# A change to a kernel

A Trainium2 kernel in Tile for eight cores. Each change is traced through the code before it is run; then its result is given, and at the end why.

## The inputs

From the reference program:

~~~python
D_MODEL = 1024
BATCH = 1
SEQ = 1024
DEPTH = 1
GLA_HEADS = 4
GLA_DK = D_MODEL // 2
GLA_DV = D_MODEL
GLA_HK = GLA_DK // GLA_HEADS
GLA_HV = GLA_DV // GLA_HEADS
GLA_RANK = 16
GLA_TAU = 16.0
GLA_CHUNK = 64
SB_HEADS = 8
SB_WIDTH = D_MODEL
SB_HD = SB_WIDTH // SB_HEADS
SB_BLOCK = 128
N_BRANCH = 2
EPS = 1e-6
SPLIT_SIZES = [GLA_DK, GLA_DK, GLA_DV, GLA_DV, GLA_RANK,
               SB_WIDTH, SB_WIDTH, SB_WIDTH, SB_WIDTH, N_BRANCH * D_MODEL]
SPLIT_IDX = [int(v) for v in np.cumsum(SPLIT_SIZES)[:-1]]
IN_COLS = int(sum(SPLIT_SIZES))
kernel_name = "gla_stickbreaking_gated_hybrid"
_drawn_inputs = setup_float32
def setup_float32(seed: int = 0) -> dict:
    key = jax.random.key(0)
    ks = jax.random.split(key, 12)
    f = jnp.float32
    x = jax.random.normal(ks[0], (BATCH, SEQ, D_MODEL), f)
    norm_g = 1.0 + 0.02 * jax.random.normal(ks[1], (D_MODEL,), f)
    w_in = jax.random.normal(ks[2], (D_MODEL, IN_COLS), f) * D_MODEL ** -0.5
    w_dec_up = jax.random.normal(ks[3], (GLA_RANK, GLA_DK), f) * GLA_RANK ** -0.5
    b_dec = 0.1 * jax.random.normal(ks[4], (GLA_DK,), f)
    gla_norm_g = 1.0 + 0.02 * jax.random.normal(ks[5], (GLA_HV,), f)
    w_pa = jax.random.normal(ks[6], (GLA_DV, D_MODEL), f) * GLA_DV ** -0.5
    w_pb = jax.random.normal(ks[7], (SB_WIDTH, D_MODEL), f) * SB_WIDTH ** -0.5
    b_gate = 0.01 * jax.random.normal(ks[8], (N_BRANCH * D_MODEL,), f)
    w_o = jax.random.normal(ks[9], (D_MODEL, D_MODEL), f) * D_MODEL ** -0.5
    final_g = 1.0 + 0.02 * jax.random.normal(ks[10], (D_MODEL,), f)
    return {"x": x, "norm_g": norm_g, "w_in": w_in, "w_dec_up": w_dec_up, "b_dec": b_dec,
            "gla_norm_g": gla_norm_g, "w_pa": w_pa, "w_pb": w_pb, "b_gate": b_gate,
            "w_o": w_o, "final_g": final_g}
def setup_float32(seed=0):
    import zlib
    import numpy as np
    out = dict(_drawn_inputs(seed))
    spreads = {}
    factors = {'norm_g': 3.724, 'b_dec': 4.247, 'gla_norm_g': 23.771, 'b_gate': 27.805, 'final_g': 8.518}
    for name, (base, spread) in spreads.items():
        noise = np.random.default_rng([zlib.crc32(name.encode()), seed]).standard_normal(out[name].shape)
        drawn = base * np.exp(spread * noise) if base else spread * noise
        out[name] = __import__('jax').numpy.asarray(drawn.astype(out[name].dtype))
    for name, factor in factors.items():
        out[name] = (out[name] * factor).astype(out[name].dtype)
    return out
def setup_inputs():
    return {k: jnp.asarray(v).astype(jnp.bfloat16) for k, v in setup_float32(0).items()}
~~~

## The kernel

This version passes the check below.

~~~python
import contextlib
import math
import numpy as np
import concourse.bass as bass
import concourse.tile as tile
from concourse import mybir
from concourse.libnrt import PhysicalAddress, get_dma_mask_from_physical, logical_to_physical_core_id
AF = mybir.ActivationFunctionType
ALU = mybir.AluOpType
BF = mybir.dt.bfloat16
F32 = mybir.dt.float32
EPS = 1e-6
GROUPS = [list(range(8))]
def input_shard_spec():
    return {}
def rev(ap):
    dims = [list(d) for d in ap.ap]
    step, n = dims[-1]
    dims[-1] = [-step, n]
    return bass.AP(ap.tensor, ap.offset + step * (n - 1), dims)
def engines_for(src, dsts, n):
    used = {}
    load = [0] * 16
    order = sorted(dsts, key=lambda d: bin(get_dma_mask_from_physical(src, d)).count("1"))
    for d in order:
        legal = [e for e in range(16) if get_dma_mask_from_physical(src, d) >> e & 1]
        pick = sorted(legal, key=lambda e: (load[e], e))[:n]
        for e in pick:
            load[e] += 1
        used[d] = sum(1 << e for e in pick)
    return used
def kernel(tc, ins, outs):
    nc = tc.nc
    x, w_in = ins["x"], ins["w_in"]
    out = outs[0]
    x2d = x[0]
    OFF_GQ, OFF_GV, OFF_GG, OFF_RK = 0, 1024, 2048, 3072
    OFF_SQ, OFF_SK, OFF_SV, OFF_SG, OFF_M = 3088, 4112, 5136, 6160, 7184
    SC = 128.0 ** -0.5
    def wcols(start, n):
        return w_in[:, bass.ds(start, n)].rearrange("(k p) c -> p k c", p=128)
    with (
        tc.sbuf_pool(name="const", bufs=1) as cp,
        tc.sbuf_pool(name="work", bufs=2) as wk,
        tc.psum_pool(name="ps", bufs=1) as ps,
        contextlib.ExitStack() as es,
    ):
        xall = cp.tile([128, 8, 1024], BF, name="xall", tag="big")
        wsq = cp.tile([128, 8, 128], BF, name="wsq", tag="wsq")
        wsk = cp.tile([128, 8, 128], BF, name="wsk", tag="wsk")
        wsg = cp.tile([128, 8, 128], BF, name="wsg", tag="wsg")
        wgx = cp.tile([128, 8, 128], BF, name="wgx", tag="wgx")
        wgg = cp.tile([128, 8, 128], BF, name="wgg", tag="wgg")
        wn = cp.tile([128, 8, 256], BF, name="wn")
        wrk = cp.tile([128, 8, 16], BF, name="wrk")
        wma = cp.tile([128, 8, 1024], BF, name="wma", tag="wma")
        wmb = cp.tile([128, 8, 1024], BF, name="wmb")
        wpa = cp.tile([128, 8, 1024], BF, name="wpa")
        wpb = cp.tile([128, 8, 1024], BF, name="wpb")
        gn8 = cp.tile([8, 128], BF, name="gn8")
        gng = cp.tile([128, 1], BF, name="gng")
        bgate = cp.tile([128, 16], BF, name="bgate")
        fg = cp.tile([128, 1024], BF, name="fg")
        wdec = cp.tile([17, 128], BF, name="wdec")
        xown = cp.tile([128, 1024], BF, name="xown")
        u = cp.tile([128, 8, 1024], BF, name="u")
        nat = cp.tile([128, 8, 256], BF, name="nat")
        gx = cp.tile([128, 1024], BF, name="gx", tag="gx")
        gx2 = cp.tile([128, 2, 1024], BF, name="gx2")
        rgla = cp.tile([128, 8, 129], BF, name="rgla")
        rsb = cp.tile([128, 8, 128], BF, name="rsb")
        es.enter_context(tc.manual_schedule(engines={
            mybir.EngineType.SP, mybir.EngineType.PE, mybir.EngineType.Activation, mybir.EngineType.DVE, mybir.EngineType.Pool}))
        nc.scalar.preload_act_table_set("natural_log_exp_and_others")
        def ld(out_, in_):
            nc.sync.dma_start(out=out_, in_=in_)
        for k in range(8):
            nc.sync.dma_start_transpose(out=xall[:, k, :], in_=x2d[:, k * 128:(k + 1) * 128])
        nc.gpsimd.dma_start(out=gn8[:], in_=ins["norm_g"][:].rearrange("(k p) -> k p", p=128))
        ident = cp.tile([128, 128], BF, name="ident")
        nc.gpsimd.memset(ident[:], 0.0)
        nc.gpsimd.affine_select(out=ident[:], in_=ident[:], compare_op=ALU.not_equal, fill=1.0,
                                base=0, pattern=[[-1, 128]], channel_multiplier=1)
        pp, pa = nc.gpsimd.partition_id(), nc.scalar.partition_id()
        def wpart(eng, w, col, k0, k1):
            eng.dma_start(out=w[:, k0:k1, :], in_=w_in[k0 * 128:k1 * 128, bass.ds(col, 128)].rearrange("(k p) c -> p k c", p=128))
        def w3(eng, p, k0, k1):
            wpart(eng, wsq, p * 128 + OFF_SQ, k0, k1)
            wpart(eng, wsk, p * 128 + OFF_SK, k0, k1)
            wpart(eng, wgx, (p >> 1) * 128 + (p & 1) * 512 + OFF_GQ, k0, k1)
        w3(nc.scalar, pa, 0, 2)
        nc.scalar.dma_start(out=wrk[:], in_=wcols(OFF_RK, 16))
        w3(nc.gpsimd, pp, 2, 4)
        w3(nc.gpsimd, pp, 4, 8)
        pid = nc.partition_id(engines=[mybir.EngineType.SP, mybir.EngineType.Pool])
        hid = nc.s_assert_within(pid >> 1, 0, 3, skip_runtime_bounds_check_because="partition id is below 8")
        par = pid & 1
        table = np.zeros((2, 128, 2), np.float32)
        table[0, :, 0], table[0, :, 1] = -1.0 / 16, math.log(SC)
        table[1, :, 0], table[1, :, 1] = 1.0 / 16, 0.0
        esl = cp.tile([128, 2], F32, name="esl")
        ld(wdec[0:16, :], ins["w_dec_up"][:, bass.ds(hid * 128, 128)])
        ld(wdec[16:17, :], ins["b_dec"][bass.ds(hid * 128, 128)].unsqueeze(0))
        ld(wn[:, :, 0:128], wcols(pid * 128 + OFF_SV, 128))
        ld(wn[:, :, 128:256], wcols(pid * 128 + OFF_GV, 128))
        ld(esl[:], nc.inline_tensor(table, name="esltab")[bass.ds(par, 1)].rearrange("a p c -> (a p) c"))
        ld(wgg[:], wcols(pid * 128 + OFF_GG, 128))
        ld(wsg[:], wcols(pid * 128 + OFF_SG, 128))
        ld(gng[:], ins["gla_norm_g"][bass.ds(par * 128, 128)].unsqueeze(1))
        ld(bgate[:], ins["b_gate"][:].rearrange("(b p) -> p b", p=128))
        def big(dst, src2d, h):
            ld(dst[:, h * 2:h * 2 + 2, :], src2d[h * 256:h * 256 + 256, :].rearrange("(k p) c -> p k c", p=128))
        wm_a, wm_b = w_in[:, OFF_M:OFF_M + 1024], w_in[:, OFF_M + 1024:OFF_M + 2048]
        big(wma, wm_a, 0)
        cmask = cp.tile([128, 128], F32, name="cmask")
        zmask = cp.tile([128, 1024], BF, name="zmask")
        ones = cp.tile([128, 128], BF, name="ones")
        neghalf = cp.tile([128, 8], F32, name="neghalf")
        epsb = cp.tile([128, 1], F32, name="epsb")
        tri = cp.tile([128, 128], BF, name="tri")
        rkT = cp.tile([17, 1024], BF, name="rkT")
        nc.gpsimd.memset(ones[:], 1.0)
        nc.gpsimd.memset(epsb[:], EPS)
        nc.gpsimd.memset(rkT[:], 1.0)
        nc.gpsimd.memset(tri[:], 1.0)
        nc.gpsimd.affine_select(out=tri[:], in_=tri[:], compare_op=ALU.is_ge, fill=0.0,
                                base=0, pattern=[[1, 128]], channel_multiplier=-1)
        nc.gpsimd.memset(tri[0:64, 64:128], 0.0)
        nc.gpsimd.memset(zmask[:], 0.0)
        nc.gpsimd.affine_select(out=zmask[:, 896:1024], in_=zmask[:, 896:1024], compare_op=ALU.is_gt, fill=1.0,
                                base=0, pattern=[[-1, 128]], channel_multiplier=1)
        nc.gpsimd.memset(cmask[:], 1.0)
        nc.gpsimd.affine_select(out=cmask[:], in_=cmask[:], compare_op=ALU.is_ge, fill=0.0,
                                base=0, pattern=[[1, 128]], channel_multiplier=-1)
        nc.gpsimd.memset(neghalf[:], -0.5)
        def tile_ps(tag, bufs=None):
            return ps.tile([128, 512], F32, tag=tag, bufs=bufs or {"mm": 2, "z": 2, "tp": 1, "o": 1, "gg": 2}[tag], name=tag)
        def mm_ps():
            return tile_ps("mm", 2)
        def gg_ps():
            return tile_ps("gg", 2)
        yall = cp.tile([128, 8, 1024], BF, name="yall", tag="big")
        cc = es.enter_context(tc.collective(replica_groups=GROUPS, shared_outs=[gx2[:], rgla[:], rsb[:], yall[:]], sems=9))
        s_gx, s_gla, s_sb, *s_y = cc.sems
        warm = wk.tile([128, 512], BF, name="warm", tag="gl")
        nc.vector.memset(warm[:], 0.0)
        pw = tile_ps("tp", 1)
        for _ in range(6):
            nc.tensor.matmul(pw[:], lhsT=warm[:, 0:128], rhs=warm[:], start=True, stop=True)
        gnf = cp.tile([128, 8], F32, name="gnf")
        prk = gg_ps()
        pgn = ps.tile([128, 8], BF, tag="gg", bufs=2, name="pgn")
        nc.tensor.transpose(pgn[:], gn8[:], ident[0:8, 0:8])
        nc.tensor.matmul(pw[:], lhsT=warm[:, 0:128], rhs=warm[:], start=True, stop=True)
        nc.vector.tensor_copy(gnf[:], pgn[:])
        pq = [mm_ps() for g in range(2)]
        pk = [tile_ps("z") for g in range(2)]
        pgx = [tile_ps(t) for t in ("tp", "o")]
        sqs, accs = [], []
        def add_sq(k):
            if k == 0:
                accs.append(sqs[0])
                return
            an = wk.tile([128, 1024], BF, name="acc", tag="A", bufs=2)
            nc.vector.tensor_tensor(out=an[:], in0=accs[-1][:], in1=sqs[k][:], op=ALU.add)
            accs.append(an)
        qT = cp.tile([128, 1024], BF, name="qT")
        kT = cp.tile([128, 1024], BF, name="kT")
        def acc_mm(w, p, k):
            for g in range(2):
                nc.tensor.matmul(p[g][:], lhsT=w[:, k, :], rhs=u[:, k, g * 512:(g + 1) * 512],
                                 start=(k == 0), stop=(k == 7))
        def rank_mm(k):
            if k == 0:
                nc.tensor.matmul(prk[:, 0:128], lhsT=warm[:, 0:128], rhs=warm[:, 0:128], start=True, stop=False)
            for i in range(8):
                nc.tensor.matmul(prk[:, i * 16:(i + 1) * 16], lhsT=u[:, k, i * 128:(i + 1) * 128], rhs=wrk[:, k, :],
                                 start=False, stop=(k == 7 and i == 7))
        for k in range(8):
            sq = wk.tile([128, 1024], BF, name="sq", tag=("sm", "PB")[k % 2])
            nc.scalar.activation(out=sq[:], in_=xall[:, k, :], func=AF.Square)
            sqs.append(sq)
            for sl in ((slice(0, 512), slice(512, 1024)) if k == 0 else (slice(0, 1024),)):
                nc.vector.tensor_scalar(out=u[:, k, sl], in0=xall[:, k, sl], scalar1=gnf[:, k:k + 1], scalar2=None, op0=ALU.mult)
            if k > 0:
                add_sq(k - 1)
            acc_mm(wsq, pq, k)
            acc_mm(wsk, pk, k)
            if k > 0:
                acc_mm(wgx, pgx, k - 1)
            if k > 1:
                rank_mm(k - 2)
        def nat_mm(i, p, which=3):
            for j in [i] * (which & 1) + [i + 1] * (which >> 1):
                for k in range(8):
                    nc.tensor.matmul(p[:, (j - i) * 256:(j - i) * 256 + 256], lhsT=u[:, k, j * 128:(j + 1) * 128], rhs=wn[:, k, :],
                                     start=(k == 0), stop=(k == 7))
        def nat_ev(j, p, eng):
            pj = p[:, (j & 1) * 256:(j & 1) * 256 + 256]
            if eng is nc.vector:
                nc.vector.tensor_scalar(out=nat[:, j, :], in0=pj, scalar1=rcol[:, j:j + 1], scalar2=None, op0=ALU.mult)
            else:
                nc.scalar.activation(out=nat[:, j, :], in_=pj, func=AF.Copy, scale=rcol[:, j:j + 1])
        add_sq(7)
        acc = accs[-1]
        nc.vector.tensor_copy(qT[:, 0:512], pq[0][:])
        rcol = cp.tile([128, 8], F32, name="rcol")
        rbc = cp.tile([128, 1024], F32, name="rbc")
        rbl = cp.tile([128, 1024], F32, name="rbl", tag="f4")
        def pbb(g):
            pb = gg_ps()
            nc.tensor.matmul(pb[:], lhsT=ones[:], rhs=acc[:, g * 512:(g + 1) * 512], start=True, stop=True)
            sl = slice(g * 512, (g + 1) * 512)
            nc.scalar.activation(out=rbl[:, sl], in_=pb[:], func=AF.Ln, scale=1.0 / 1024, bias=epsb[:])
        rank_mm(6)
        rank_mm(7)
        pss = prk[:, 128:136]
        for i in range(8):
            nc.tensor.matmul(pss[:, i:i + 1], lhsT=acc[:, i * 128:(i + 1) * 128], rhs=ones[:, 0:1], start=True, stop=True)
        nc.scalar.activation(out=rcol[:], in_=pss, func=AF.Ln, scale=1.0 / 1024, bias=epsb[:])
        nc.scalar.activation(out=rcol[:], in_=rcol[:], func=AF.Exp, scale=-0.5)
        rkn = cp.tile([128, 8, 16], BF, name="rkn")
        nc.vector.tensor_tensor(out=rkn[:], in0=prk[:, 0:128].rearrange("p (a b) -> p a b", a=8),
                                in1=rcol[:].unsqueeze(2).to_broadcast([128, 8, 16]), op=ALU.mult)
        pbb(0)
        acc_mm(wgx, pgx, 7)
        nc.scalar.activation(out=qT[:, 512:1024], in_=pq[1][:], func=AF.Copy)
        pn0 = mm_ps()
        nat_mm(0, pn0, 1)
        pbb(1)
        for g in range(2):
            sl = slice(g * 512, (g + 1) * 512)
            nc.scalar.activation(out=rbc[:, sl], in_=rbl[:, sl], func=AF.Exp, scale=-0.5)
        nc.scalar.preload_act_table_set("softplus")
        rq = cp.tile([128, 2, 8], F32, name="rq")
        nc.gpsimd.tensor_scalar(out=rq[:, 1, :], in0=rcol[:], scalar1=-SC, scalar2=None, op0=ALU.mult)
        spb = cp.tile([128, 8, 128], BF, name="spb", tag="sp")
        tpr = ps.tile([128, 8, 128], BF, tag="gg", bufs=2, name="tpr")
        for i in range(8):
            nc.tensor.transpose(tpr[0:16, i, :], rkn[:, i, :], ident[:])
        for g in range(2):
            nc.vector.tensor_copy(rkT[0:16, g * 512:(g + 1) * 512], tpr[0:16, g * 4:g * 4 + 4, :].rearrange("p a b -> p (a b)"))
        nat_mm(0, pn0, 2)
        for g in range(2):
            pd = gg_ps()
            for c in range(4):
                i = g * 4 + c
                nc.tensor.matmul(pd[:, c * 128:(c + 1) * 128], lhsT=rkT[:, i * 128:(i + 1) * 128], rhs=wdec[:], start=True, stop=True)
            nc.scalar.activation(out=spb[:, g * 4:g * 4 + 4, :], in_=pd[:].rearrange("p (a b) -> p a b", a=4), func=AF.Softplus, scale=-1.0)
        nc.scalar.preload_act_table_set("natural_log_exp_and_others")
        pgs = wk.tile([128, 1024], F32, name="pgs", tag="sm")
        for g in range(2):
            sl = slice(g * 512, (g + 1) * 512)
            nc.vector.tensor_tensor(out=kT[:, sl], in0=pk[g][:], in1=rbc[:, sl], op=ALU.mult)
        for g in range(2):
            sl = slice(g * 512, (g + 1) * 512)
            nc.vector.tensor_tensor(out=pgs[:, sl], in0=pgx[g][:], in1=rbc[:, sl], op=ALU.mult)
        pn2 = mm_ps()
        nat_mm(2, pn2, 1)
        E = cp.tile([128, 1024], F32, name="E", tag="f4")
        Pl = cp.tile([128, 8, 2], F32, name="Pl")
        pbc = []
        for g in range(2):
            pb = gg_ps()
            for c in range(4):
                nc.tensor.matmul(pb[:, c * 128:(c + 1) * 128], lhsT=spb[:, g * 4 + c, :], rhs=tri[:], start=True, stop=True)
            pbc.append(pb)
        nat_ev(0, pn0, nc.vector)
        nat_ev(1, pn0, nc.vector)
        for g in range(2):
            sl = slice(g * 512, (g + 1) * 512)
            nc.scalar.activation(out=E[:, sl], in_=pbc[g][:], func=AF.Exp, scale=esl[:, 0:1], bias=esl[:, 1:2])
            nc.vector.tensor_tensor(out=gx[:, sl], in0=pgs[:, sl], in1=E[:, sl], op=ALU.mult)
        for g in range(2):
            nc.scalar.activation(out=Pl[:, g * 4:g * 4 + 4, :], in_=pbc[g][:].rearrange("p (a c b) -> p a c b", c=2, b=64)[:, :, :, 63],
                                 func=AF.Exp, scale=-1.0 / 16)
        nc.scalar.preload_act_table_set("sigmoid_and_others")
        Pe, Po = Pl[:, :, 0:1], Pl[:, :, 1:2]
        hown = cp.tile([128, 8, 128], BF, name="hown")
        own = bass.ds(pid * 128, 128)
        nc.gpsimd.tensor_tensor(out=hown[:], in0=u[:, :, own], in1=rbc[:, own].unsqueeze(1).to_broadcast([128, 8, 128]), op=ALU.mult)
        gngf = cp.tile([128, 1], F32, name="gngf")
        nc.gpsimd.tensor_copy(gngf[:], gng[:])
        bgf = cp.tile([128, 16], F32, name="bgf")
        nc.gpsimd.tensor_copy(bgf[:], bgate[:])
        PeP = cp.tile([128, 8], F32, name="PeP")
        nc.gpsimd.tensor_tensor(out=PeP[:], in0=Pl[:, :, 0], in1=Pl[:, :, 1], op=ALU.mult)
        def proj(w, g, tag="mm"):
            p = tile_ps(tag)
            for k in range(8):
                nc.tensor.matmul(p[:], lhsT=w[:, k, :], rhs=u[:, k, g * 512:(g + 1) * 512],
                                 start=(k == 0), stop=(k == 7))
            return p
        def send(*sends):
            for arm in tc.SwitchCoreId([mybir.EngineType.Pool], n=128):
                rank = arm.logical % 8
                base = arm.logical - rank
                for sem, items_of, n in sends:
                    items = items_of(rank)
                    if not items:
                        continue
                    phys = [logical_to_physical_core_id(base + d, arm.node_id_4, trn_type="TRN2") for d, _, _ in items]
                    masks = engines_for(int(arm) % 128, phys, n)
                    trs = []
                    for (d, o, i), ph in zip(items, phys):
                        pa = PhysicalAddress.from_phys(ph, node_id=arm.node_id_4)
                        trs.append(bass.RemoteDMATransfer(
                            dma_engine_mask=masks[ph], src=bass.Src(i),
                            dst=bass.Dst(o, rid=pa.rid, pnc=pa.pnc, write_sem=sem.sem)))
                    cc.remote_dma_fused(trs)
        send((s_gx, lambda r: [(r & 6, gx2[:, r & 1, :], gx[:]), (r | 1, gx2[:, r & 1, :], gx[:])], 8))
        cc.wait_inc(s_gx, 16, acquire=[gx2[:]], expected_ns=2500)
        def hold(t, after):
            nc.gpsimd.tensor_copy(t, after)
        hold(wma[0:1, 2, 0:1], gx[0:1, 1023:1024])
        for h in range(1, 4):
            big(wma, wm_a, h)
        for h in range(4):
            big(wmb, wm_b, h)
        for h in range(4):
            big(wpa, ins["w_pa"], h)
        sgg = cp.tile([128, 1024], BF, name="sgg")
        ssg = cp.tile([128, 1024], BF, name="ssg")
        def gate_raw(p):
            gr = wk.tile([128, 512], BF, name="gr", tag="gr")
            nc.scalar.activation(out=gr[:], in_=p[:], func=AF.Copy)
            return gr
        def gate_gl(gr, g, eng=nc.gpsimd):
            gl = wk.tile([128, 512], BF, name="gl", tag="gl")
            eng.tensor_tensor(out=gl[:], in0=gr[:], in1=rbc[:, g * 512:(g + 1) * 512], op=ALU.mult)
            return gl
        def gate_sig(gl):
            sgt = wk.tile([128, 512], BF, name="sgt", tag="sgt")
            nc.scalar.activation(out=sgt[:], in_=gl[:], func=AF.Sigmoid)
            return sgt
        def gate_mul(dst, g, gl, sgt, eng=nc.gpsimd):
            eng.tensor_tensor(out=dst[:, g * 512:(g + 1) * 512], in0=gl[:], in1=sgt[:], op=ALU.mult)
        fillers = []
        def fill(cols):
            while fillers and cols > 0:
                c, f = fillers.pop(0)
                f()
                cols -= c
        def fill_gate(w, dst, g):
            box = []
            def one(k):
                if k == 0:
                    box.append(mm_ps())
                nc.tensor.matmul(box[0][:], lhsT=w[:, k, :], rhs=u[:, k, g * 512:(g + 1) * 512],
                                 start=(k == 0), stop=(k == 7))
            def done():
                box.append(gate_gl(gate_raw(box[0]), g) if g else gate_gl(box[0], g, nc.vector))
            def done2():
                gate_mul(dst, g, box[1], gate_sig(box[1]), nc.vector)
            fillers.extend((512, lambda k=k: one(k)) for k in range(8))
            fillers.append((0, done))
            return done2
        def fill_rows(w, rhs, q, done):
            box = []
            def one(c):
                if c == 0:
                    box.append(mm_ps())
                blk = (q * 4 + c) & 7
                for k in range(8):
                    nc.tensor.matmul(box[0][:, c * 128:(c + 1) * 128], lhsT=w[:, k, blk * 128:(blk + 1) * 128],
                                     rhs=rhs[:, k, :], start=(k == 0), stop=(k == 7))
            fillers.extend((1024, lambda c=c: one(c)) for c in range(4))
            fillers.append((0, lambda: done(box[0], q)))
        osb = cp.tile([128, 8, 128], BF, name="osb")
        sbst = {}
        PBs = [wk.tile([128, 1025], F32, name="PB", tag="PB") for _ in range(2)]
        for t in PBs:
            nc.gpsimd.memset(t[:, 1024:1025], 1.0)
        def sb_z(i):
            L = (i + 1) * 128
            il = slice(i * 128, (i + 1) * 128)
            sm = wk.tile([128, 1024], F32, name="sm", tag="sm")
            for c0 in range(0, L, 512):
                c1 = min(L, c0 + 512)
                z = tile_ps("z", 2)
                nc.tensor.matmul(z[:, 0:c1 - c0], lhsT=qT[:, il], rhs=kT[:, c0:c1], start=True, stop=True)
                nc.scalar.activation(out=sm[:, c0:c1], in_=z[:, 0:c1 - c0], func=AF.Sigmoid, scale=rq[:, 1, i:i + 1])
            sbst[i] = sm
        def sb_scan(i):
            L = (i + 1) * 128
            sm = sbst[i]
            nc.vector.tensor_tensor_scan(out=rev(PBs[i % 2][:, 1024 - L:1024]), data0=rev(sm[:, 0:L]), data1=rev(zmask[:, 1024 - L:1024]),
                                         initial=1.0, op0=ALU.mult, op1=ALU.max)
        def sb_a(i, m):
            L = (i + 1) * 128
            PB = PBs[i % 2]
            A = wk.tile([128, 1024], BF, name="A", tag="A")
            if m:
                nc.gpsimd.tensor_tensor(out=A[:, L - m:L], in0=PB[:, 1025 - m:1025], in1=PB[:, 1024 - m:1024], op=ALU.subtract)
            if L > m:
                nc.vector.tensor_tensor(out=A[:, 0:L - m], in0=PB[:, 1025 - L:1025 - m], in1=PB[:, 1024 - L:1024 - m], op=ALU.subtract)
            sbst[i] = A
        def sb_t(i):
            A = sbst[i]
            tag = {0: "gg", 2: "gg", 6: "mm"}.get(i, "tp")
            ta = ps.tile([128, 8, 128], BF, tag=tag, bufs=1 if tag == "tp" else 2, name="tp")
            for j in range(i + 1):
                nc.tensor.transpose(ta[:, j, :], A[:, j * 128:(j + 1) * 128], ident[:])
            AT = wk.tile([128, 8, 128], BF, name="AT")
            nc.scalar.activation(out=AT[:, 0:i + 1, :], in_=ta[:, 0:i + 1, :], func=AF.Copy)
            sbst[i] = AT
        ob = {}
        def sb_av(i):
            AT = sbst[i]
            if i % 4 == 3:
                ob[i // 4] = tile_ps("o", 1) if i > 3 else gg_ps()
            po = ob[i // 4]
            c = (i % 4) * 128
            for j in range(i + 1):
                nc.tensor.matmul(po[:, c:c + 128], lhsT=nat[:, j, 0:128], rhs=AT[:, j, :], start=(j == 0), stop=(j == i))
        def sb_o(h):
            nc.vector.tensor_tensor(out=osb[:, h * 4:h * 4 + 4, :], in0=ob[h][:, 0:512].rearrange("p (a t) -> p a t", a=4),
                                    in1=ssg[:, h * 512:(h + 1) * 512].rearrange("p (a t) -> p a t", a=4), op=ALU.mult)
        kt = cp.tile([128, 8, 2, 64], BF, name="kt")
        q2 = cp.tile([128, 8, 2, 64], BF, name="q2")
        kd = cp.tile([128, 8, 2, 64], BF, name="kd")
        qe, ke = gx2[:, 0, :], gx2[:, 1, :]
        ke4 = ke.rearrange("p (a c b) -> p a c b", c=2, b=64)
        qe4 = qe.rearrange("p (a c b) -> p a c b", c=2, b=64)
        ktf = kt[:].rearrange("p a c b -> p (a c b)")
        kdf = kd[:].rearrange("p a c b -> p (a c b)")
        q2f = q2[:].rearrange("p a c b -> p (a c b)")
        ogla = cp.tile([128, 8, 129], BF, name="ogla")
        at = cp.tile([128, 1024], BF, name="at", tag="wsq")
        ktn = cp.tile([128, 7, 128], BF, name="ktn", tag="wsk")
        Sb = cp.tile([128, 7, 128], BF, name="Sb", tag="wgx")
        Sf = cp.tile([128, 7, 128], F32, name="Sf", tag="sp")
        osq = cp.tile([128, 1024], BF, name="osq", tag="gx")
        hs = [slice(0, 4), slice(4, 8)]
        def gla_kt():
            for a in hs:
                nc.gpsimd.tensor_tensor(out=kt[:, a, 0, :], in0=ke4[:, a, 0, :], in1=Pe[:, a, :].to_broadcast([128, 4, 64]), op=ALU.mult)
            nc.scalar.activation(out=kt[:, :, 1, :], in_=ke4[:, :, 1, :], func=AF.Copy)
        def gla_kd():
            for a in hs:
                nc.gpsimd.tensor_tensor(out=kd[:, a], in0=kt[:, a], in1=Po[:, a, :].unsqueeze(2).to_broadcast([128, 4, 2, 64]), op=ALU.mult)
        def gla_q2():
            for a in hs:
                nc.gpsimd.tensor_tensor(out=q2[:, a, 1, :], in0=qe4[:, a, 1, :], in1=Pe[:, a, :].to_broadcast([128, 4, 64]), op=ALU.mult)
        def gla_attn():
            for h in range(2):
                pa = mm_ps()
                for c in range(4):
                    b = h * 4 + c
                    bl = slice(b * 128, (b + 1) * 128)
                    nc.tensor.matmul(pa[:, c * 128:c * 128 + 64], lhsT=ke[:, bl], rhs=qe[:, b * 128:b * 128 + 64], start=True, stop=True)
                    nc.tensor.matmul(pa[:, c * 128 + 64:c * 128 + 128], lhsT=ktf[:, bl], rhs=qe[:, b * 128 + 64:b * 128 + 128], start=True, stop=True)
                nc.vector.tensor_tensor(out=at[:, h * 512:(h + 1) * 512].rearrange("p (b t) -> p b t", b=4), in0=pa[:].rearrange("p (b t) -> p b t", b=4),
                                        in1=cmask[:].unsqueeze(1).to_broadcast([128, 4, 128]), op=ALU.mult)
        def gla_ktn():
            tk = ps.tile([128, 8, 128], BF, tag="tp", bufs=1, name="tp")
            for b in range(7):
                nc.tensor.transpose(tk[:, b, :], kdf[:, b * 128:(b + 1) * 128], ident[:])
            nc.scalar.activation(out=ktn[:], in_=tk[:, 0:7, :], func=AF.Copy)
        def gla_G():
            pG = [gg_ps(), gg_ps()]
            for b in range(7):
                nc.tensor.matmul(pG[b // 4][:, b % 4 * 128:b % 4 * 128 + 128], lhsT=ktn[:, b, :], rhs=nat[:, b, 128:256], start=True, stop=True)
            return pG
        def gla_S(pG):
            for b in range(7):
                Gb = pG[b // 4][:, b % 4 * 128:b % 4 * 128 + 128]
                if b == 0:
                    nc.vector.tensor_copy(Sf[:, 0, :], Gb)
                else:
                    nc.vector.scalar_tensor_tensor(out=Sf[:, b, :], in0=Sf[:, b - 1, :], scalar=PeP[:, b:b + 1],
                                                   in1=Gb, op0=ALU.mult, op1=ALU.add)
                if b == 3:
                    nc.gpsimd.tensor_copy(Sb[:, 0:4, :], Sf[:, 0:4, :])
            nc.gpsimd.tensor_copy(Sb[:, 4:7, :], Sf[:, 4:7, :])
        def gla_out():
            po = [gg_ps(), gg_ps()]
            for b in range(8):
                bl = slice(b * 128, (b + 1) * 128)
                pb = po[b // 4][:, b % 4 * 128:b % 4 * 128 + 128]
                nc.tensor.matmul(pb, lhsT=nat[:, b, 128:256], rhs=at[:, bl], start=True, stop=(b == 0))
                if b > 0:
                    nc.tensor.matmul(pb, lhsT=Sb[:, b - 1, :], rhs=q2f[:, bl], start=False, stop=True)
            return po
        def gla_og(po):
            og = []
            for h in range(2):
                og.append(wk.tile([128, 512], BF, name="og", tag="og"))
                nc.scalar.activation(out=og[h][:], in_=po[h][:], func=AF.Copy, scale=gngf[:])
            return og
        def gla_sq(po):
            for h in range(2):
                nc.scalar.activation(out=osq[:, h * 512:(h + 1) * 512], in_=po[h][:], func=AF.Square)
        def gla_ev(og, h, eng):
            hl = slice(h * 512, (h + 1) * 512)
            eng.tensor_tensor(out=ogla[:, h * 4:h * 4 + 4, 0:128], in0=og[h][:].rearrange("p (b t) -> p b t", b=4),
                              in1=sgg[:, hl].rearrange("p (b t) -> p b t", b=4), op=ALU.mult)
        def gla_ss():
            pso = tile_ps("z", 2)
            for b in range(8):
                nc.tensor.matmul(pso[:, b:b + 1], lhsT=osq[:, b * 128:(b + 1) * 128], rhs=ones[:, 0:1], start=True, stop=True)
            nc.vector.tensor_copy(ogla[:, :, 128], pso[:, 0:8])
        gates = cp.tile([128, 16, 128], BF, name="gates", tag="bc")
        def mg_done(p, q):
            for c in range(4):
                blk = q * 4 + c
                nc.scalar.activation(out=gates[:, blk, :], in_=p[:, c * 128:(c + 1) * 128], func=AF.Sigmoid,
                                     bias=bgf[:, blk:blk + 1])
        sb_z(7)
        nat_mm(2, pn2, 2)
        for j in (2, 3):
            nat_ev(j, pn2, nc.vector)
        p0 = proj(wgg, 0)
        p1 = proj(wgg, 1)
        sb_scan(7)
        gla_kt()
        gr0 = gate_raw(p0)
        sb_a(7, 0)
        sb_z(6)
        gr1 = gate_raw(p1)
        nc.scalar.activation(out=q2[:, :, 0, :], in_=qe4[:, :, 0, :], func=AF.Copy)
        gla_kd()
        gl0 = gate_gl(gr0, 0)
        sg0 = gate_sig(gl0)
        gl1 = gate_gl(gr1, 1)
        pn4, pn6 = gg_ps(), gg_ps()
        nat_mm(4, pn4)
        nat_mm(6, pn6, 1)
        sb_t(7)
        nat_ev(4, pn4, nc.scalar)
        nat_ev(5, pn4, nc.scalar)
        sb_scan(6)
        gla_attn()
        sb_z(5)
        nat_mm(6, pn6, 2)
        nat_ev(6, pn6, nc.scalar)
        nat_ev(7, pn6, nc.scalar)
        sb_a(6, 256)
        sb_scan(5)
        gla_ktn()
        gla_q2()
        gate_mul(sgg, 0, gl0, sg0)
        d2 = fill_gate(wsg, ssg, 1)
        d3 = fill_gate(wsg, ssg, 0)
        fill_rows(wma, hown, 0, mg_done)
        fill_rows(wma, hown, 1, mg_done)
        for q in (2, 3):
            fill_rows(wmb, hown, q, mg_done)
        fill(2048)
        sb_av(7)
        sb_t(6)
        pG = gla_G()
        sb_z(4)
        sb_a(5, 128)
        gla_S(pG)
        sb_scan(4)
        fill(1024)
        sb_t(5)
        sb_z(3)
        sg1 = gate_sig(gl1)
        gate_mul(sgg, 1, gl1, sg1)
        sb_a(4, 128)
        fill(512)
        sb_av(6)
        fill(512)
        sb_scan(3)
        fill(1024)
        po = gla_out()
        sb_z(2)
        sb_a(3, 0)
        fill(2048)
        sb_t(4)
        og = gla_og(po)
        gla_sq(po)
        gla_ev(og, 0, nc.gpsimd)
        sb_scan(2)
        sb_av(5)
        sb_a(2, 0)
        gla_ev(og, 1, nc.vector)
        sb_z(1)
        fill(1536)
        sb_t(3)
        fill(2048)
        gla_ss()
        send((s_gla, lambda r: [(d, rgla[:, r, :], ogla[:, d, :]) for d in range(8)], 2))
        cc.wait_inc(s_gla, 16, acquire=[rgla[:]], expected_ns=2500)
        hold(wpb[0:1, 0, 0:1], ogla[0:1, 7, 128:129])
        for h in range(4):
            big(wpb, ins["w_pb"], h)
        sb_av(4)
        sb_scan(1)
        sb_a(1, 0)
        d2()
        sb_o(1)
        fill(2048)
        sb_t(2)
        sb_z(0)
        fill(1024)
        sb_scan(0)
        sb_a(0, 0)
        d3()
        sb_av(3)
        fill(2560)
        sb_t(1)
        ss4 = cp.tile([128, 4], F32, name="ss4")
        nc.vector.tensor_reduce(out=ss4[:], in_=rgla[:, :, 128:129].rearrange("p (h c) o -> p h c o", c=2),
                                axis=mybir.AxisListType.XY, op=ALU.add)
        nc.vector.tensor_scalar(out=ss4[:], in0=ss4[:], scalar1=1.0 / 256, scalar2=EPS, op0=ALU.mult, op1=ALU.add)
        rn = cp.tile([128, 4], F32, name="rn")
        nc.gpsimd.tensor_tensor(out=rn[:], in0=ss4[:], in1=neghalf[:, 0:4], op=ALU.pow)
        rnh = cp.tile([128, 2, 4], BF, name="rnh")
        nc.gpsimd.tensor_copy(rnh[:, 0, :], rn[:])
        nc.gpsimd.tensor_tensor(out=rnh[:, 1, :], in0=rn[:], in1=rnh[:, 0, :], op=ALU.subtract)
        sb_av(2)
        fill(2560)
        sb_t(0)
        sb_av(1)
        prn = tile_ps("z", 2)
        for h4 in range(4):
            for part in range(2):
                nc.tensor.matmul(prn[:, h4 * 128:(h4 + 1) * 128], lhsT=rnh[:, part, h4:h4 + 1].to_broadcast([128, 128]), rhs=ident[:],
                                 start=(part == 0), stop=(part == 1))
        oa = cp.tile([128, 4, 2, 128], BF, name="oa", tag="oa")
        prn3 = prn[:].rearrange("p (h t) -> p h t", h=4)
        rg4 = rgla[:].rearrange("p (h c) f -> p h c f", c=2)
        for c in range(2):
            nc.vector.tensor_tensor(out=oa[:, :, c, :], in0=rg4[:, :, c, 0:128], in1=prn3, op=ALU.mult)
        fill(2560)
        sb_av(0)
        sb_o(0)
        wo = cp.tile([128, 8, 1024], BF, name="wo", tag="wma")
        send((s_sb, lambda r: [(d, rsb[:, r, :], osb[:, d, :]) for d in range(8)], 2))
        cc.wait_inc(s_sb, 16, acquire=[rsb[:]], expected_ns=2500)
        hold(wo[0:1, 0, 0:1], osb[0:1, 0, 0:1])
        ld(xown[:], x2d[bass.ds(pid * 128, 128), :])
        for h in range(4):
            big(wo, ins["w_o"], h)
        ld(fg[:], ins["final_g"][:].partition_broadcast(128))
        fill(1 << 20)
        oa8 = oa[:].rearrange("p h c t -> p (h c) t")
        ya = cp.tile([128, 8, 128], BF, name="ya", tag="ya")
        def ya_done(p, q):
            nc.vector.tensor_tensor(out=ya[:, q * 4:q * 4 + 4, :], in0=p[:].rearrange("p (a t) -> p a t", a=4),
                                    in1=gates[:, q * 4:q * 4 + 4, :], op=ALU.mult)
        mT = cp.tile([128, 8, 128], BF, name="mT", tag="wgg")
        def yb_done(p, q):
            yb = wk.tile([128, 4, 128], BF, name="yb", tag="sgt")
            nc.vector.tensor_tensor(out=yb[:], in0=p[:].rearrange("p (a t) -> p a t", a=4),
                                    in1=gates[:, 8 + q * 4:12 + q * 4, :], op=ALU.mult)
            nc.vector.tensor_tensor(out=mT[:, q * 4:q * 4 + 4, :], in0=yb[:], in1=ya[:, q * 4:q * 4 + 4, :], op=ALU.add)
        for q in range(2):
            fill_rows(wpa, oa8, q, ya_done)
        for q in range(2):
            fill_rows(wpb, rsb, q, yb_done)
        fill(1 << 20)
        nc.scalar.preload_act_table_set("natural_log_exp_and_others")
        fs = cp.tile([128, 3], F32, name="fs")
        fb = cp.tile([128, 2], F32, name="fb")
        sqj = wk.tile([128, 512], BF, name="sqj", tag="sgt")
        parts = [(0, 512), (512, 256), (768, 256)]
        p2 = [tile_ps("z"), gg_ps(), gg_ps()]
        nc.tensor.matmul(p2[2][:, 0:256], lhsT=ident[:], rhs=xown[:, 768:1024], start=True, stop=False)
        for kh in range(2):
            for (c, n), p in zip(parts, p2):
                for k in range(kh * 4, kh * 4 + 4):
                    nc.tensor.matmul(p[:, 0:n], lhsT=mT[:, k, :], rhs=wo[:, k, c:c + n], start=(k == 0 and c < 768), stop=(k == 7))
        xo = [wk.tile([128, 512], F32, name="xo", tag="sm") for _ in range(2)]
        for j in range(2):
            c, n = parts[j]
            nc.vector.tensor_tensor(out=xo[j][:, 0:n], in0=p2[j][:, 0:n], in1=xown[:, c:c + n], op=ALU.add)
            p2[j] = xo[j]
        nc.scalar.activation(out=sqj[:], in_=p2[0][:], func=AF.Square, accum_out=fs[:, 0:1])
        sqk = wk.tile([128, 512], BF, name="sqk", tag="sgt")
        nc.vector.scalar_tensor_tensor(out=sqk[:, 0:256], in0=p2[1][:, 0:256], scalar=1.0, in1=p2[1][:, 0:256],
                                       op0=ALU.mult, op1=ALU.mult, accum_out=fs[:, 1:2])
        nc.scalar.activation(out=sqj[:, 0:256], in_=p2[2][:, 0:256], func=AF.Square, accum_out=fs[:, 2:3])
        nc.vector.tensor_scalar(out=fb[:, 0:1], in0=fs[:, 1:2], scalar1=1.0 / 1024, scalar2=EPS, op0=ALU.mult, op1=ALU.add)
        nc.vector.tensor_scalar(out=fb[:, 1:2], in0=fs[:, 0:1], scalar1=1.0 / 1024, scalar2=fb[:, 0:1], op0=ALU.mult, op1=ALU.add)
        frs = cp.tile([128, 1], F32, name="frs")
        nc.scalar.activation(out=frs[:], in_=fs[:, 2:3], func=AF.Ln, scale=1.0 / 1024, bias=fb[:, 1:2])
        nc.scalar.activation(out=frs[:], in_=frs[:], func=AF.Exp, scale=-0.5)
        yo = cp.tile([128, 1024], BF, name="yo", tag="wsg")
        o3 = out[0].rearrange("(r p) f -> p r f", p=128)
        pieces = [(slice(p0, p1), slice(c, c + 256)) for c, p0, p1 in (
            (0, 0, 64), (0, 64, 128), (256, 0, 128), (512, 0, 128), (768, 0, 64), (768, 64, 128))]
        for j, (ps_, sl) in enumerate(pieces):
            if ps_.start == 0:
                c = sl.start
                p, off = (p2[0], c) if c < 512 else (p2[c // 256 - 1], 0)
                nc.vector.scalar_tensor_tensor(out=yo[:, sl], in0=p[:, off:off + 256], scalar=frs[:], in1=fg[:, sl], op0=ALU.mult, op1=ALU.mult)
        send(*[(s_y[j], lambda r, ps_=ps_, sl=sl: [(0, yall[ps_, r, sl], yo[ps_, sl])] if r else [], 8)
               for j, (ps_, sl) in enumerate(pieces)])
        with tc.If(pid == 0):
            for g in range(2):
                nc.sync.dma_start(out=o3[:, 0, g * 512:(g + 1) * 512], in_=yo[:, g * 512:(g + 1) * 512])
            for j, (ps_, sl) in enumerate(pieces):
                cc.wait_inc(s_y[j], 56, acquire=[yall[ps_, 1:8, sl]])
                nc.sync.dma_start(out=o3[ps_, 1:8, sl], in_=yall[ps_, 1:8, sl])
~~~

## The check

Each version is built for the chip and then run in the instruction-level simulator with its race detector on. The run must end, and the outputs must be finite and agree with the reference within bounds. A version can fail by a data race, a semaphore race, a deadlock, NaN or inf, wrong values, a read of memory that it has not written, or a refusal by the build. The simulator fills memory that was never written with NaN and refuses most reads of bytes that still belong to an earlier tile. Tile gives a tile its slot at its first write; tiles of one tag take their slots in the order in which the code first writes them, while other ready work may be reordered; a deadlock over slots is found when the kernel is built. The race detector takes semaphore waits and drains, with what follows from them, as order. Queue order serves between TensorE's matmuls and transposes, except in the row-tile case below; on another engine it does not order a compute instruction's write after an earlier compute instruction's read, whatever the distance. It also counts as data races, when nothing orders them, two engines on one PSUM bank and 32-partition quadrant, reads included; two matmuls from different row tiles of one tiling mode into one bank and quadrant; and two Pool instructions in which different Q7 cores both read or both write the same 16 partitions, the cores being counted from each operand's start partition. A wait on an engine's compute instruction covers its earlier compute instructions. Most reads of SBUF or PSUM bytes last written under another tensor's name are refused, padding included.

## Change 1, to the kernel above

~~~diff
--- before.py
+++ after.py
@@ -140,7 +140,7 @@
         def gg_ps():
             return tile_ps("gg", 2)
         yall = cp.tile([128, 8, 1024], BF, name="yall", tag="big")
-        cc = es.enter_context(tc.collective(replica_groups=GROUPS, shared_outs=[gx2[:], rgla[:], rsb[:], yall[:]], sems=9))
+        cc = es.enter_context(tc.collective(replica_groups=GROUPS, shared_outs=[gx2[:], rgla[:], rsb[:], yall[:]], sems=10))
         s_gx, s_gla, s_sb, *s_y = cc.sems
         warm = wk.tile([128, 512], BF, name="warm", tag="gl")
         nc.vector.memset(warm[:], 0.0)
@@ -669,25 +669,28 @@
             c, n = parts[j]
             nc.vector.tensor_tensor(out=xo[j][:, 0:n], in0=p2[j][:, 0:n], in1=xown[:, c:c + n], op=ALU.add)
             p2[j] = xo[j]
-        nc.scalar.activation(out=sqj[:], in_=p2[0][:], func=AF.Square, accum_out=fs[:, 0:1])
+        nc.scalar.activation(out=sqj[:], in_=p2[0][:], func=AF.Square, scale=1.0 / 32, accum_out=fs[:, 0:1])
         sqk = wk.tile([128, 512], BF, name="sqk", tag="sgt")
-        nc.vector.scalar_tensor_tensor(out=sqk[:, 0:256], in0=p2[1][:, 0:256], scalar=1.0, in1=p2[1][:, 0:256],
+        nc.vector.scalar_tensor_tensor(out=sqk[:, 0:256], in0=p2[1][:, 0:256], scalar=1.0 / 1024, in1=p2[1][:, 0:256],
                                        op0=ALU.mult, op1=ALU.mult, accum_out=fs[:, 1:2])
-        nc.scalar.activation(out=sqj[:, 0:256], in_=p2[2][:, 0:256], func=AF.Square, accum_out=fs[:, 2:3])
-        nc.vector.tensor_scalar(out=fb[:, 0:1], in0=fs[:, 1:2], scalar1=1.0 / 1024, scalar2=EPS, op0=ALU.mult, op1=ALU.add)
-        nc.vector.tensor_scalar(out=fb[:, 1:2], in0=fs[:, 0:1], scalar1=1.0 / 1024, scalar2=fb[:, 0:1], op0=ALU.mult, op1=ALU.add)
+        nc.scalar.activation(out=sqj[:, 0:256], in_=p2[2][:, 0:256], func=AF.Square, scale=1.0 / 32, accum_out=fs[:, 2:3])
+        xf = wk.tile([128, 512], F32, name="xf", tag="A")
+        nc.vector.tensor_tensor(out=xf[:, 0:256], in0=p2[1][:, 0:256], in1=fg[:, 512:768], op=ALU.mult)
+        nc.vector.tensor_scalar(out=fb[:, 1:2], in0=fs[:, 0:1], scalar1=fs[:, 1:2], scalar2=EPS, op0=ALU.add, op1=ALU.add)
+        nc.vector.tensor_tensor(out=xf[:, 256:512], in0=p2[2][:, 0:256], in1=fg[:, 768:1024], op=ALU.mult)
         frs = cp.tile([128, 1], F32, name="frs")
-        nc.scalar.activation(out=frs[:], in_=fs[:, 2:3], func=AF.Ln, scale=1.0 / 1024, bias=fb[:, 1:2])
+        nc.scalar.activation(out=frs[:], in_=fs[:, 2:3], func=AF.Ln, bias=fb[:, 1:2])
         nc.scalar.activation(out=frs[:], in_=frs[:], func=AF.Exp, scale=-0.5)
         yo = cp.tile([128, 1024], BF, name="yo", tag="wsg")
         o3 = out[0].rearrange("(r p) f -> p r f", p=128)
         pieces = [(slice(p0, p1), slice(c, c + 256)) for c, p0, p1 in (
-            (0, 0, 64), (0, 64, 128), (256, 0, 128), (512, 0, 128), (768, 0, 64), (768, 64, 128))]
+            (0, 0, 64), (0, 64, 128), (256, 0, 64), (256, 64, 128), (512, 0, 128), (768, 0, 64), (768, 64, 128))]
         for j, (ps_, sl) in enumerate(pieces):
-            if ps_.start == 0:
-                c = sl.start
-                p, off = (p2[0], c) if c < 512 else (p2[c // 256 - 1], 0)
-                nc.vector.scalar_tensor_tensor(out=yo[:, sl], in0=p[:, off:off + 256], scalar=frs[:], in1=fg[:, sl], op0=ALU.mult, op1=ALU.mult)
+            c = sl.start
+            if ps_.start == 0 and c < 512:
+                nc.vector.scalar_tensor_tensor(out=yo[:, sl], in0=p2[0][:, sl], scalar=frs[:], in1=fg[:, sl], op0=ALU.mult, op1=ALU.mult)
+            elif ps_.start == 0:
+                nc.scalar.activation(out=yo[:, sl], in_=xf[:, c - 512:c - 256], func=AF.Copy, scale=frs[:])
         send(*[(s_y[j], lambda r, ps_=ps_, sl=sl: [(0, yall[ps_, r, sl], yo[ps_, sl])] if r else [], 8)
                for j, (ps_, sl) in enumerate(pieces)])
         with tc.If(pid == 0):
~~~

### Trace

1. The hunks.
 - `sems=9` becomes `sems=10`; the starred `s_y` grows.
 - The squares: both `Square` activations gain `scale=1.0 / 32`, and the VectorE one takes `scalar=1.0 / 1024`. They touch `sqj`, `sqk`, `fs`, `p2[0..2]`.
 - New tile `xf` [128,512] F32, pool `wk`, tag "A"; two VectorE multiplies write it from `p2[1]`, `p2[2]` and `fg`.
 - `fb[:, 1:2]` comes from one `tensor_scalar`; the write of `fb[:, 0:1]` goes. `Ln` loses its scale.
 - `pieces` goes from 6 to 7: columns 256:512 are cut at partition 64.
 - `yo` columns 512:1024 are now written by ScalarE from `xf`; columns 0:512 stay on VectorE.

2. Semaphores. `s_gx, s_gla, s_sb, *s_y = cc.sems` leaves 10 − 3 = 7 entries in `s_y`. `pieces` has 7 entries: (0,0:64), (0,64:128), (256,0:64), (256,64:128), (512,0:128), (768,0:64), (768,64:128). Indices run 0 to 6 on both the send and the wait side, so each piece has its own semaphore and none is shared.

3. Does `cc.wait_inc(s_y[j], 56, ...)` still match? Seven senders (`if r else []` drops rank 0) each use `n` = 8 engines, giving 7 × 8 = 56 per piece. The same arithmetic gives 2 × 8 = 16 for `s_gx` and 8 × 2 = 16 for `s_gla`. The count follows the engine mask, not the partition count; pieces 0 and 1 already had 64 partitions with this number. The new pieces 2 and 3 get 56 each. The lambda binds `ps_=ps_, sl=sl`, so no late binding occurs.

4. Coverage. Sender r writes `yall[ps_, r, sl]`; core 0 acquires `yall[ps_, 1:8, sl]` and copies it to `o3[ps_, 1:8, sl]`. For j = 2 that is partitions 0:64, columns 256:512; for j = 3, partitions 64:128 of the same columns. The seven rectangles tile 128 × 1024 once, with no overlap and no hole. Rank 0's rows come from `yo` in two DMAs, `yo[:, 0:512]` (VectorE) and `yo[:, 512:1024]` (ScalarE).

5. The writing loop. j = 0: c = 0, start 0, VectorE writes columns 0:256 from `p2[0][:, 0:256]`. j = 1 starts at 64, so neither branch runs. j = 2: c = 256, VectorE writes 256:512 over all partitions. j = 3 is skipped. j = 4: c = 512, ScalarE reads `xf[:, 0:256]`. j = 5: c = 768, ScalarE reads `xf[:, 256:512]`. j = 6 is skipped. All of `yo` is written before `send` reads it. `p2[0]` is by then `xo[0]`, F32 [128,512], so `[:, sl]` is in bounds.

6. The arithmetic. `Square` with scale 1/32 gives (x/32)² = x²/1024, accumulated into `fs[:, 0:1]` and `fs[:, 2:3]`. The VectorE form gives (x · 1/1024) · x into `fs[:, 1:2]`. Then `fb[:, 1:2]` = fs0 + fs1 + EPS, and `Ln` takes fs2 + fb, which is the mean square plus EPS. `Exp` at −0.5 yields the reciprocal root. For the last half, frs · (x · fg) replaces (x · frs) · fg, with `xf` held in F32. Only rounding differs.

7. Unwritten bytes. Is `fb[:, 0:1]` still read? The sole uses of `fb` are now the write and the read of column 1. `fs` columns 0, 1 and 2 are each written before their read. `xf` columns 0:256 and 256:512 are both written before ScalarE reads them, under the name `xf`.

8. Slot of `xf`. Tag "A" has two slots: seven `acc` tiles (k = 1..7), then eight `A` tiles (i = 7..0), then `xf`. As the sixteenth tile, `xf` takes the slot of the fourteenth, `A` of i = 1, last read by the transposes of `sb_t(1)`. Those stand before `sb_t(0)`, far ahead in the PE stream, and depend on nothing after `xf`. The size is 512 × 4 = 2048 bytes, equal to 1024 × 2, so the pool does not grow and no slot cycle forms.

9. Operand rules. The first multiply reads `p2[1]`, which is `xo[1]` in SBUF, and `fg` in SBUF, both from partition 0. The second has one PSUM input, `p2[2]`, and one SBUF input; the Trainium skill's PSUM page allows VectorE at most one tensor input from PSUM. The `tensor_scalar` has a [128,1] F32 pointer scalar and an immediate. `Copy` with a per-partition F32 `scale` reads SBUF and writes BF16 to SBUF, inside ScalarE's abilities. `Copy` is one of the fillers that the skill's ScalarE page puts in every table set.

10. The bank of `p2[2]`. ScalarE reads it in `nc.scalar.activation(out=sqj[:, 0:256], in_=p2[2][:, 0:256], ...)`; VectorE now reads it in `xf[:, 256:512]`. Formerly VectorE read it only after `frs`, which depended on that square. Now no value links the two: the preceding `tensor_scalar` waits for `fs[:, 0:1]`, made by the first square, not the second. The Trainium skill's PSUM page counts two engines reading one bank and quadrant as a collision. Does anything order them? The code names no semaphore here, so order rests on the generated ones: the framework serialises any same-bank pair of two engines within a tensor, reads not excepted. Both accesses are to the one `p2[2]` tile, so the later VectorE read waits for the ScalarE read. `manual_schedule` fixes the issue order; nothing printed switches that tracking off, and the other dependences in this section rest on the same generated waits.

11. Can that wait close a cycle? The second ScalarE square needs the first square, PE's result in `p2[2]`, and nothing of `xf`. VectorE then writes `xf`, after which ScalarE's `Ln` needs `fb`, issued on VectorE before that read. ScalarE's copies to `yo` need `frs` and `xf`. Every arrow points forward in program order.

12. The other banks. `p2[0]` and `p2[1]` were rebound to `xo`, so their later reads are in SBUF. `p2[1]` and `p2[2]` hold separate "gg" slots, and a PSUM tile is padded to a bank; VectorE's earlier `xo[1]` read is of another bank.

13. `yo` over `wsg`. The first writer is VectorE, yet ScalarE now writes too. Could ScalarE write while PE still reads `wsg`? The `wsg` matmuls belong to `fill_gate`, long before the `wo` matmuls. ScalarE's square of `p2[2]` waits for the last `wo` matmuls, and a wait on PE covers its earlier instructions. `yo` has disjoint columns for the two writers, and `send` depends on both.

14. `xf` against the sends. Nothing is written to the "A" tag after `xf`, so ScalarE's reads meet no later writer. The second square overwrites `sqj` on ScalarE as it did, with its own tracked order.

15. Weighing. Semaphore counts, coverage, scaling and slots all close. The riskiest new access is VectorE's read of `p2[2]` for `xf[:, 256:512]` beside ScalarE's square of it; it closes by same-tile bank tracking between two engines. If that failed, a PSUM bank race would come first. The forecast is a pass.

Verdict before the run: it passes the check (chance of passing: 87 in 100).

### Result

The version passed the check.

## Why change 1 passed

A near version deadlocked:

~~~text
concourse.bass_interp.DeadlockException: Deadlock detected!
Tile xf_1638 (needed by I-1639, InstTensorTensor from kernel.py::678) is waiting for a slot of tag 'sm' of pool 'work' (bufs=2); all of that tag's slots are held by xo_1630, xo_1631.
If the tiles on a line above must be live at the same time, raise bufs= for their tag or give some of them another tag.
Core 0, ins I-1640, InstTensorScalarPtr from kernel.py::679 deadlocked waiting for instruction I-1639, InstTensorTensor from kernel.py::678 to start in instruction I-1640
[cut]
~~~

From that version to this one:

~~~diff
--- before.py
+++ after.py
@@ -675,5 +675,5 @@
                                        op0=ALU.mult, op1=ALU.mult, accum_out=fs[:, 1:2])
         nc.scalar.activation(out=sqj[:, 0:256], in_=p2[2][:, 0:256], func=AF.Square, scale=1.0 / 32, accum_out=fs[:, 2:3])
-        xf = wk.tile([128, 512], F32, name="xf", tag="sm")
+        xf = wk.tile([128, 512], F32, name="xf", tag="A")
         nc.vector.tensor_tensor(out=xf[:, 0:256], in0=p2[1][:, 0:256], in1=fg[:, 512:768], op=ALU.mult)
         nc.vector.tensor_scalar(out=fb[:, 1:2], in0=fs[:, 0:1], scalar1=fs[:, 1:2], scalar2=EPS, op0=ALU.add, op1=ALU.add)
~~~

The likeliest break was the slot for the new tile `xf`. Its first write is `in0=p2[1][:, 0:256]` times `fg`, and `p2[0]`, `p2[1]` are by then the two `xo` tiles of tag "sm".

In the near version `xf` also had tag "sm". The message says its slot is awaited while all are "held by xo_1630, xo_1631". One `xo` is read by the very multiply that first writes `xf` (I-1639). The other is read by the `yo` products, which need `frs`, hence `fb[:, 1:2]`. The message shows I-1640, the `tensor_scalar` that writes it, waiting behind I-1639. Neither `xo` can be released first.

`tag="A"` removes this. That tag's last two tiles are `A` of i = 1 and i = 0, read last by the transposes of `sb_t(1)` and `sb_t(0)`; nothing there depends on `xf`. Deciding rule, from the message and the stated slot rule: a tile whose first write must precede the release of every slot of its tag deadlocks. The build finds it, so nothing of the near version reaches a chip.

The other risk, VectorE and ScalarE both reading `p2[2]`, is kept apart by same-tile bank tracking; the pass fits that, though the chip was not run.

The trace in hindsight. The forecast was right. Step 8 decided it. Its recount holds: seven `acc` tiles, eight `A` tiles, then `xf` as sixteenth, following the fourteenth, `A` of i = 1; 512 × 4 and 1024 × 2 are both 2048 bytes. Step 2's 3 + 7 = 10 semaphores, step 3's 7 × 8 = 56 and step 5's seven pieces also hold. 

Step 3's increments per engine rest on library code left out, and step 10 on generated waits that are not printed. The pass settles both doubts for the simulator only.

To carry over: when a change adds a tile under an existing tag and all of that tag's slots are held at the new tile's first write, check that some current holder can be released before that write: its last read must be neither that write's own input nor a reader downstream of it or of what queues behind it.
